# A change to a kernel

A Trainium2 kernel in Tile. Each change is traced through the code before it is run; then its result is given, and at the end why.

## The inputs

From the reference program:

~~~python
D_MODEL = 1024
BATCH = 1
SEQ = 512
DEPTH = 2
HEAD_DIM = 128
N_MEM_TOK = 256
MEM_HEADS = 4
MEM_W = MEM_HEADS * HEAD_DIM
A_GROUPS = ((128, 1), (512, 4), (2048, 16))
N_A_GROUPS = len(A_GROUPS)
A_HEADS = 8
A_W = A_HEADS * HEAD_DIM
B_Q_HEADS = 8
B_KV_HEADS = 2
B_GROUP = B_Q_HEADS // B_KV_HEADS
B_W = B_Q_HEADS * HEAD_DIM
B_KV_W = B_KV_HEADS * HEAD_DIM
MIX_W = A_W
BRANCH_W = MIX_W + MEM_W
IN_A = 3 * N_A_GROUPS * A_W + MEM_W + BRANCH_W
IN_B = B_W + 2 * B_KV_W + MEM_W + BRANCH_W
ROPE_THETA = 500000.0
ROT_DIM_A = HEAD_DIM // 4
AXIAL_THETA = 10000.0
GRID_W = 64
Q_BLOCK = 128
EPS = 1e-6
N_A = (DEPTH + 1) // 2
N_B = DEPTH // 2
kernel_name = 'hybrid_dilated_axial_gqa_encoder'
_drawn_inputs = setup_inputs
def setup_inputs(seed: int = 0) -> dict:
    key = jax.random.key(seed)
    ks = jax.random.split(key, 16)
    nrm = jax.random.normal
    f32 = jnp.float32
    return {
        'x': nrm(ks[0], (BATCH, SEQ, D_MODEL), f32),
        'mem': nrm(ks[1], (BATCH, N_MEM_TOK, D_MODEL), f32),
        'norm_g': 1.0 + 0.01 * nrm(ks[2], (DEPTH, D_MODEL), f32),
        'mem_norm_g': 1.0 + 0.01 * nrm(ks[3], (DEPTH, D_MODEL), f32),
        'w_mem_kv': nrm(ks[4], (DEPTH, D_MODEL, 2 * MEM_W), f32) * D_MODEL ** -0.5,
        'mem_qn_g': 1.0 + 0.01 * nrm(ks[5], (DEPTH, HEAD_DIM), f32),
        'mem_kn_g': 1.0 + 0.01 * nrm(ks[6], (DEPTH, HEAD_DIM), f32),
        'w_out': nrm(ks[7], (DEPTH, BRANCH_W, D_MODEL), f32) * BRANCH_W ** -0.5,
        'w_in_a': nrm(ks[8], (N_A, D_MODEL, IN_A), f32) * D_MODEL ** -0.5,
        'qn_a': 1.0 + 0.01 * nrm(ks[9], (N_A, N_A_GROUPS, HEAD_DIM), f32),
        'kn_a': 1.0 + 0.01 * nrm(ks[10], (N_A, N_A_GROUPS, HEAD_DIM), f32),
        'w_in_b': nrm(ks[11], (N_B, D_MODEL, IN_B), f32) * D_MODEL ** -0.5,
        'qn_b': 1.0 + 0.01 * nrm(ks[12], (N_B, HEAD_DIM), f32),
        'kn_b': 1.0 + 0.01 * nrm(ks[13], (N_B, HEAD_DIM), f32),
    }
def setup_inputs(seed=0):
    import zlib
    import numpy as np
    out = dict(_drawn_inputs(seed))
    spreads = {}
    factors = {'norm_g': 8.0,
     'mem_norm_g': 8.0,
     'mem_qn_g': 8.0,
     'mem_kn_g': 8.0,
     'qn_a': 8.0,
     'kn_a': 8.0,
     'qn_b': 8.0,
     'kn_b': 8.0}
    for name, (base, spread) in spreads.items():
        noise = np.random.default_rng([zlib.crc32(name.encode()), seed]).standard_normal(out[name].shape)
        drawn = base * np.exp(spread * noise) if base else spread * noise
        out[name] = __import__('jax').numpy.asarray(drawn.astype(out[name].dtype))
    for name, factor in factors.items():
        out[name] = (out[name] * factor).astype(out[name].dtype)
    return out
~~~

## The kernel

This version passes the check below. Parts that the changes do not touch are left out, as marked.

~~~python
import math
from contextlib import ExitStack
import numpy as np
import concourse.bass as bass
import concourse.tile as tile
from concourse import mybir
from concourse._compat import with_exitstack
F32 = mybir.dt.float32
F32R = mybir.dt.float32r
AF = mybir.ActivationFunctionType
ALU = mybir.AluOpType
AX = mybir.AxisListType
PSUM = bass.MemoryType.PSUM
DRAM = bass.MemoryType.DRAM
D, S, NM = 1024, 512, 256
# ... lines 16 to 32 stand in the diff
        except StopIteration:
            q.remove(t)
    def tick(self, bulk=None):
        self.slot += 1
        for t in list(self.urgent):
            if t[0] <= self.slot:
                self._step(self.urgent, t)
        n = bulk or BULK
        for t in self.bulk[:ACTIVE]:
# ... lines 42 to 47 stand in the diff
@with_exitstack
def trunk_kernel(ctx: ExitStack, tc: tile.TileContext, x, mem, wall, norm_g, mem_norm_g, gcol,
                 qn_a, kn_a, qn_b, kn_b, ident_d, mask_d, tab_a, tab_b, out):
    nc = tc.nc
    V, A, G, T = nc.vector, nc.scalar, nc.gpsimd, nc.tensor
    pool = ctx.enter_context(tc.tile_pool(name="pool", bufs=1))
    small = ctx.enter_context(tc.tile_pool(name="small", bufs=6))
    psum = ctx.enter_context(tc.tile_pool(name="psum", bufs=4, space=PSUM))
    dram = ctx.enter_context(tc.tile_pool(name="dram", bufs=4, space=DRAM))
    ctx.enter_context(tc.manual_schedule())
    drv = Driver()
    def big(dt=F32, name="big"):
# ... lines 60 to 67 stand in the diff
        return psum.tile([128, 512], F32, tag="at", name=name, bufs=4)
    def sm(n, name):
        return small.tile([128, n], F32, tag="sm%d" % n, name=name)
    def split(hi, lo, src, act=True):
        if act:
            A.copy(hi, src)
        else:
            V.tensor_copy(hi, src)
        V.tensor_tensor(lo, src, hi.bitcast(F32), ALU.subtract)
    def mm3(o, lh, ll, rh, rl, start, stop):
        T.matmul(o, lh, rh, start=start, stop=False, skip_group_check=True)
# ... lines 79 to 85 stand in the diff
        if i < n_pieces:
            count["dma"] += 1
# ... lines 88 to 102 stand in the diff
        r = []
        for _ in range(2):
            wh, wo = ready.pop(0)
            r += [(wh[:, k], wo[:, k]) for k in range(2)]
# ... lines 107 to 112 stand in the diff
                if pre:
                    pre(u, b)
# ... lines 115 to 127 stand in the diff
        e = sm(n, "mse")
        G.tensor_scalar(e, ss, EPS, None, ALU.add)
        G.tensor_tensor(r, e, half[:, 0:n], ALU.pow)
        return r
# ... lines 132 to 165 stand in the diff
        def group(w, u, b, p):
            for k in range(4):
                kk = 4 * u + k
                mm3(p, sels[b](act, 0, kk), sels[b](act, 1, kk), w[k][0], w[k][1], kk == 0, kk == 7)
        chunk(2, len(sels), group, evac, pre)
    def proj_e(act, evac):
        def group(w, u, b, p):
# ... lines 173 to 179 stand in the diff
        for j in range(n):
            jk = small.tile([128, 128], F32, tag="junk", name="junk", bufs=2)
            A.activation(jk, p[:, j * 128:(j + 1) * 128], AF.Square, scale=QS, accum_out=ss[:, j:j + 1])
        return rstd_of(ss, n)
    def head_mul(p, r, n=4):
        xn = s2(name="xn").rearrange("p (a b) -> p a b", a=4)
        V.tensor_tensor(xn[:, 0:n], p.rearrange("p (a b) -> p a b", a=4)[:, 0:n],
                        r[:, 0:n, None].to_broadcast([128, n, 128]), ALU.mult)
        return xn
    def transpose4(xn, n=4):
        p = at("qT")
        for j in range(n):
            T.transpose(p[:, j * 128:(j + 1) * 128], xn[:, j, :], ident)
        return p.rearrange("p (a b) -> p a b", a=4)
    gq_m = [gc[:, 6 + i:7 + i] for i in range(2)]
# ... lines 195 to 216 stand in the diff
            yield 1
            xn = head_mul(p, r)
# ... lines 219 to 232 stand in the diff
    def mem_q(layer, pre=None):
        qh = big(F32R, "qmh").rearrange("p (h t) -> p h t", h=4)
# ... lines 235 to 291 stand in the diff
            t = big(F32R, "y").rearrange("p (h a t) -> p h a t", h=2, a=2)
            yt += [(t[:, i, 0], t[:, i, 1]) for i in range(2)]
        def ev(b, p):
            t = s2(name="th")
# ... lines 296 to 306 stand in the diff
        for n in range(2):
            def group(w, u, b, p):
                cs = slice(b * 128, (b + 1) * 128)
                while any(ys[4 * u + k] is None for k in range(4)):
                    drv.tick()
                for k in range(4):
                    kk = 4 * u + k
                    mm3(p, ys[kk][0][:, cs], ys[kk][1][:, cs], w[k][0], w[k][1], kk == 0, kk == 11)
# ... lines 315 to 332 stand in the diff
    nc.sync.dma_start(mask, mask_d)
    nc.sync.dma_start(tabA, tab_a.rearrange("p (a b c d) -> p a b c d", a=2, b=2, c=4))
# ... lines 335 to 358 stand in the diff
                n1(3)
                n2(2)
            if b == 1:
                n3(2)
                n2(3)
            if b == 2:
                n3(3)
    def setup():
        V.tensor_scalar(gc[:, 0:3], gc[:, 0:3], QS, None, ALU.mult)
        V.tensor_scalar(gc[:, 6:8], gc[:, 6:8], QS, None, ALU.mult)
        V.memset(gc[0:32, 0:6], 1.0)
        V.tensor_scalar(grA[:, 0], grA[:, 0], QS, None, ALU.mult)
        yield 1
        for g in range(3):
            for qk in range(2):
                for cs_ in range(2):
                    G.tensor_tensor(ropeA[:, g, qk, cs_], tabA[:, min(g, 1), cs_],
                                    grA[:, qk, g, None, :].to_broadcast([128, 4, 32]), ALU.mult)
# ... lines 377 to 388 stand in the diff
    km, vm = mem_kv(0, M)
    om, oa = [], []
    drv.later(mem_attn(qmh, qml, km, vm, om), 3)
    def qk_chunk(g):
        t = big(name="qkT").rearrange("p (h t) -> p h t", h=4)
        def ev(b, p):
# ... lines 395 to 397 left out
            ta = small.tile([128, 4, 32], F32, tag="ta", name="ta", bufs=2)
            tb_ = small.tile([128, 4, 32], F32, tag="tb", name="tb", bufs=2)
            for i, (rt, cs_) in enumerate(((ta, 0), (tb_, 1))):
                for qk in range(2):
                    hs = slice(2 * qk, 2 * qk + 2)
                    G.tensor_tensor(rt[:, hs], xn[:, hs, 0:32],
                                    ropeA[:, g, qk, cs_, b, None, :].to_broadcast([128, 2, 32]), ALU.mult)
            yield 1
            V.tensor_tensor(xn[:, :, 0:16], ta[:, :, 0:16], tb_[:, :, 16:32], ALU.subtract)
            V.tensor_tensor(xn[:, :, 16:32], ta[:, :, 16:32], tb_[:, :, 0:16], ALU.add)
# ... lines 408 to 415 stand in the diff
        t = big(name="v").rearrange("p (b e) -> p b e", b=4)
        def ev(b, p):
# ... lines 418 to 426 stand in the diff
    def attn_a(qk, vs, hv):
        st = small.tile([128, 2, 2, 2, 4], F32, tag="st", name="st", bufs=2)
        prob = []
        todo = []
        def exps():
            for dst, o, j, b, c0, c1 in todo:
                A.activation(dst[:, b, c0:c1], dst[:, b, c0:c1], AF.Exp, bias=st[:, o, j, 0, b:b + 1],
                             scale=-1.0, accum_out=st[:, o, j, 1, b:b + 1])
            todo.clear()
        for j in range(2):
            pt = big(name="p").rearrange("p (o b k) -> p o b k", o=2, b=4)
            prob.append(pt)
            G.memset(pt[:, 0, 0, 0:64], 0.0)
            G.memset(pt[:, 0, 3, 192:256], 0.0)
            for o in range(2):
                dst = pt[:, o]
# ... lines 443 to 448 stand in the diff
                        if o == 0:
                            lo, hi = max(0, 128 * b - 64), min(S, 128 * b + 192)
                            c0 = lo - (128 * b - 64)
                            c1 = c0 + hi - lo
                            T.matmul(sp[:, i, c0:c1], qk[0][:, j, qs], qk[0][:, 2 + j, lo:hi],
                                     start=True, stop=True, skip_group_check=True)
                        else:
                            c0, c1 = 0, 256
# ... lines 457 to 465 stand in the diff
        exps()
        yield 1
        ds = dram.tile([S, 2, 4], F32, name="ds")
        nat_v = ds.rearrange("(b p) o s -> p b o s", b=4)
        str_v = ds.rearrange("(p b) o s -> p b o s", b=4)
        stp = small.tile([128, 2, 4, 4], F32, tag="stp", name="stp", bufs=2)
        oth = small.tile([128, 2, 4, 4], F32, tag="oth", name="oth", bufs=2)
        V.tensor_copy(stp, st.rearrange("p o j s b -> p o b (j s)"))
# ... lines 474 to 482 left out
        nm = sm(16, "nmM")
        V.tensor_tensor(nm, own[:, :, 0], oth_[:, :, 0], ALU.min)
        d = small.tile([128, 2, 16], F32, tag="d", name="d", bufs=2)
        V.tensor_tensor(d[:, 0], nm, own[:, :, 0], ALU.subtract)
        V.tensor_tensor(d[:, 1], nm, oth_[:, :, 0], ALU.subtract)
        e = small.tile([128, 2, 16], F32, tag="e", name="e", bufs=2)
        A.activation(e, d, AF.Exp)
        yield 1
        w = small.tile([128, 2, 16], F32, tag="w", name="w", bufs=2)
        V.tensor_tensor(w[:, 0], e[:, 0], own[:, :, 1], ALU.mult)
        V.tensor_tensor(w[:, 1], e[:, 1], oth_[:, :, 1], ALU.mult)
        dn = sm(16, "dn")
        V.tensor_tensor(dn, w[:, 0], w[:, 1], ALU.add)
        rd = sm(16, "rd")
        V.reciprocal(rd, dn)
        c = small.tile([128, 2, 4, 2], F32, tag="c", name="c", bufs=2)
        V.tensor_tensor(c.rearrange("p o b j -> p (o b j)"), e[:, 0], rd, ALU.mult)
        while len(vs) < 3:
# ... lines 501 to 503 left out
        pts, rs = {}, [osum("oa"), osum("oa")]
        for i in range(len(items) + 2):
            if i < len(items):
                j, o = items[i]
                pp = prob[j][:, o]
                for b in range(4):
                    c0, c1 = (64 if o == 0 and b == 0 else 0), (192 if o == 0 and b == 3 else 256)
                    V.tensor_scalar(pp[:, b, c0:c1], pp[:, b, c0:c1], c[:, o, b, j:j + 1], None, ALU.mult)
            if i >= 2:
                j, o = items[i - 2]
                hs = slice((hv + j) * 128, (hv + j + 1) * 128)
                oo = at("oo")
                for b in range(4):
                    cs = slice(b * 128, (b + 1) * 128)
# ... lines 518 to 528 stand in the diff
                pts[j, o] = []
                for k in range(2):
                    pt = at("pt")
# ... lines 532 to 541 stand in the diff
        vs = []
        for pr in range(2):
            qk = [qk_chunk(g) for g in range(3)]
            drv.later(attn_a(qk, vs, 2 * pr), 4)
            if pr == 0:
                for g in range(3):
                    vs.append(v_chunk(g))
    ys = [None] * 12
    gate_chunk(om, 0, ys, 0)
# ... lines 551 to 560 stand in the diff
    def load_x(src):
        def ld(i):
            n, b = divmod(i, 4)
            xr[i] = s2(name="xr")
            nc.sync.dma_start(xr[i], src[b * 128:(b + 1) * 128, n * 512:(n + 1) * 512])
        return ld
    ldx = load_x(x)
    def ev_o(n, b, p):
        i = 4 * n + b
        if i == 0:
            ldx(0)
            ldx(1)
# ... lines 573 to 593 stand in the diff
    qmh, qml = mem_q(1)
    om, ob = [], []
    drv.later(mem_attn(qmh, qml, km, vm, om), 3)
    ropeB = big(name="ropeB").rearrange("p (q c b e) -> p q c b e", q=2, c=2, b=4)
    tb_raw = s2(name="tbraw").rearrange("p (c b e) -> p c b e", c=2, b=4)
    nc.sync.dma_start(tb_raw, tab_b.rearrange("p (c b e) -> p c b e", c=2, b=4))
    grB = s2(name="grB")[:, 0:256].rearrange("p (a e) -> p a e", a=2)
    nc.sync.dma_start(grB[:, 0], qn_b.to_broadcast([128, 128]))
    nc.sync.dma_start(grB[:, 1], kn_b.to_broadcast([128, 128]))
    def setup_b():
        V.tensor_scalar(grB[:, 0], grB[:, 0], QS, None, ALU.mult)
        for qk in range(2):
            for cs_ in range(2):
                G.tensor_tensor(ropeB[:, qk, cs_].rearrange("p b (h e) -> p b h e", h=2),
                                tb_raw[:, cs_, :, None, :].to_broadcast([128, 4, 2, 64]),
                                grB[:, qk].rearrange("p (h e) -> p h e", h=2)[:, None].to_broadcast([128, 4, 2, 64]), ALU.mult)
        yield 1
    drv.spawn(setup_b(), 2)
    def rope_b(xn, n, qk, b):
        ta = s2(name="ta").rearrange("p (a b) -> p a b", a=4)
        sb = s2(name="sb").rearrange("p (a b) -> p a b", a=4)
        V.tensor_tensor(ta[:, 0:n], xn[:, 0:n], ropeB[:, qk, 0, b, None, :].to_broadcast([128, n, 128]), ALU.mult)
        G.tensor_tensor(sb[:, 0:n], xn[:, 0:n], ropeB[:, qk, 1, b, None, :].to_broadcast([128, n, 128]), ALU.mult)
        yield 1
        V.tensor_tensor(xn[:, 0:n, 0:64], ta[:, 0:n, 0:64], sb[:, 0:n, 64:128], ALU.subtract)
        V.tensor_tensor(xn[:, 0:n, 64:128], ta[:, 0:n, 64:128], sb[:, 0:n, 0:64], ALU.add)
# ... lines 620 to 677 stand in the diff
        def ev_q(b, p, qh=qh, ql=ql):
            r = head_sq(p)
            yield 1
            xn = head_mul(p, r)
# ... lines 682 to 694 stand in the diff
        if i == 0:
            ldx(0)
            ldx(1)
            yield 1
        if i + 2 < 8:
            ldx(i + 2)
        V.tensor_tensor(xr[i], p, xr[i], ALU.add)
        nc.scalar.dma_start(out[b * 128:(b + 1) * 128, n * 512:(n + 1) * 512], xr[i])
        yield 1
    out_proj(ys, ev_o2)
    drv.drain()
def _pieces(w):
    k = w.shape[0]
    return w.reshape(k // 256, 2, 128, 512).transpose(0, 2, 1, 3).reshape(k // 256, 128, 1024)
def _weights(w_in_a, w_in_b, w_mem_kv, w_out):
    wa, wb = w_in_a[0], w_in_b[0]
    out = []
    def cols(w, *starts, n=512):
        out.append(_pieces(np.concatenate([w[:, s:s + n] for s in starts], axis=1)))
    def w_o(w):
        for c in range(2):
            p = w[:, c * 512:(c + 1) * 512]
            out.append(_pieces(np.concatenate([p[1024:], p[:1024]], axis=0)))
# ... lines 718 to 720 left out
    for hf in range(2):
        for pr in range(2):
            for g in range(3):
                q0 = g * 1024 + (4 * hf + 2 * pr) * 128
                cols(wa, q0, 3072 + q0, n=256)
            if pr == 0:
# ... lines 727 to 729 left out
        cols(wa, s)
    w_o(w_out[0])
    cols(w_mem_kv[1], 0)
    cols(w_mem_kv[1], 512)
    cols(wb, 1536)
# ... lines 735 to 741 stand in the diff
def _constants():
    def inv(dim, theta):
        e = -np.arange(0, dim, 2, dtype=np.float32) / np.float32(dim)
        return (np.float64(theta) ** e.astype(np.float64)).astype(np.float32)
    pos = np.arange(S)
    ang = pos.astype(np.float32)[:, None] * inv(32, 500000.0)[None, :]
    tok = np.stack([np.arange(S).reshape(4, 128).T, np.arange(S).reshape(128, 4)], axis=1)
    a = ang[tok].astype(np.float64)
    tab_a = np.stack([np.cos(a), np.sin(a)], axis=2)
    tab_a = np.concatenate([tab_a, tab_a], axis=-1).astype(np.float32).reshape(128, 512)
    iv = inv(64, 10000.0)
    angb = np.concatenate([(pos // 64).astype(np.float32)[:, None] * iv, (pos % 64).astype(np.float32)[:, None] * iv], axis=1)
    b = angb[tok[:, 0]].astype(np.float64)
    tab_b = np.stack([np.cos(b), np.sin(b)], axis=1).astype(np.float32).reshape(128, 512)
# ... lines 756 to 759 left out
    ok_s = np.concatenate([np.abs(p - k) <= 64, (p - k) % 4 == 0], axis=1)
    mask = np.where(np.concatenate([ok_l, ok_s], axis=1), 0.0, -1e30).astype(np.float32)
    return np.eye(128, dtype=np.float32), mask, tab_a, tab_b
def _arrays(inputs):
    f = {k: np.asarray(v) for k, v in inputs.items()}
    ident, mask, tab_a, tab_b = _constants()
    gcol = np.stack([f["qn_a"][0, 0], f["qn_a"][0, 1], f["qn_a"][0, 2], f["kn_a"][0, 0], f["kn_a"][0, 1], f["kn_a"][0, 2],
                     f["mem_qn_g"][0], f["mem_qn_g"][1], f["mem_kn_g"][0], f["mem_kn_g"][1]], axis=1)
    return {
        "x": f["x"][0], "mem": f["mem"][0],
        "wall": _weights(f["w_in_a"], f["w_in_b"], f["w_mem_kv"], f["w_out"]),
        "norm_g": f["norm_g"], "mem_norm_g": f["mem_norm_g"], "gcol": np.ascontiguousarray(gcol),
        "qn_a": f["qn_a"], "kn_a": f["kn_a"], "qn_b": f["qn_b"], "kn_b": f["kn_b"],
        "ident": ident, "mask": mask, "tab_a": tab_a, "tab_b": tab_b,
    }
# ... lines 775 to 781 stand in the diff
        arrays[f"in_{name}_dram"] = a
        args.append(nc.dram_tensor(f"in_{name}_dram", a.shape, mybir.dt.from_np(a.dtype), kind="ExternalInput").ap())
    args.append(nc.dram_tensor("out_0_dram", (S, D), F32, kind="ExternalOutput").ap())
    with tile.TileContext(nc) as tc:
        trunk_kernel(tc, *args)
    r = _run(nc, [arrays], core_ids=[0])
    return r.results[0]["out_0_dram"].reshape(1, S, D)
~~~

## The check

Each version is built for the chip and then run in the instruction-level simulator with its race detector on. The run must end, and the outputs must be finite and agree with the reference within bounds. A version can fail by a data race, a semaphore race, a deadlock, NaN or inf, wrong values, a read of memory that it has not written, or a refusal by the build. The simulator fills memory that was never written with NaN and refuses most reads of bytes that still belong to an earlier tile. Tile gives a tile its slot at its first write; tiles of one tag take their slots in the order in which the code first writes them, while other ready work may be reordered; a deadlock over slots is found when the kernel is built.

## Change 1, to the kernel above

~~~diff
--- before.py
+++ after.py
@@ -16,17 +16,20 @@
 EPS = 1e-6
 QS = 128 ** -0.5
 TCKW = {}
-NBIG, NS2, NWL = 14, 9, 3
+NBIG, NS2, NWL, SCRATCH = 10, 10, 3, 4096
 BULK, ACTIVE = 2, 1
 class Driver:
     def __init__(self):
         self.slot = 0
         self.urgent = []
         self.bulk = []
+        self.after = []
     def spawn(self, gen, delay=0):
         self.urgent.append([self.slot + delay, gen])
     def later(self, gen, delay=0):
         self.bulk.append([self.slot + delay, gen])
+    def late(self, f):
+        self.after.append(f)
     def _step(self, q, t):
         try:
             t[0] = self.slot + max(1, next(t[1]))
@@ -42,6 +45,9 @@
             if n and t[0] <= self.slot:
                 self._step(self.bulk, t)
                 n -= 1
+        for f in self.after:
+            f()
+        self.after = []
     def drain(self):
         while self.urgent or self.bulk:
             self.tick(ACTIVE)
@@ -60,8 +66,8 @@
         return pool.tile([128, 2048], dt, tag="big", name=name, bufs=NBIG)
     def s2(dt=F32, name="s2"):
         return pool.tile([128, 512], dt, tag="s2", name=name, bufs=NS2)
-    def osum(name):
-        return pool.tile([128, S], F32, tag="osum", name=name, bufs=12)
+    def osum(name, dt=F32):
+        return pool.tile([128, S], dt, tag="osum", name=name, bufs=12)
     def pj(name="pj"):
         return psum.tile([128, 512], F32, tag="pj", name=name, bufs=4)
     def at(name="at"):
@@ -79,7 +85,7 @@
         T.matmul(o, lh, rl, start=False, stop=False, skip_group_check=True)
         T.matmul(o, ll, rh, start=False, stop=stop, skip_group_check=True)
     n_pieces = wall.shape[0]
-    landed, ready = [], []
+    landed, half_split, ready = [], [], []
     count = {"dma": 0, "split": 0}
     def w_dma():
         i = count["dma"]
@@ -88,15 +94,18 @@
             wl = pool.tile([128, 1024], F32, tag="wl", name="wl", bufs=NWL)
             nc.sync.dma_start(wl, wall[i])
             landed.append(wl)
-    def w_split():
+    def w_hi():
         if count["split"] < n_pieces:
             count["split"] += 1
             wl = landed.pop(0)
             wh = pool.tile([128, 2, 512], F32R, tag="wh", name="wh", bufs=4)
             wo = pool.tile([128, 2, 512], F32R, tag="wo", name="wo", bufs=4)
-            fl = wh.rearrange("p a b -> p (a b)")
-            A.copy(fl, wl)
-            V.tensor_tensor(wo.rearrange("p a b -> p (a b)"), wl, fl.bitcast(F32), ALU.subtract)
+            A.copy(wh.rearrange("p a b -> p (a b)"), wl)
+            half_split.append((wl, wh, wo))
+    def w_lo():
+        if half_split:
+            wl, wh, wo = half_split.pop(0)
+            V.tensor_tensor(wo.rearrange("p a b -> p (a b)"), wl, wh.rearrange("p a b -> p (a b)").bitcast(F32), ALU.subtract)
             ready.append((wh, wo))
             w_dma()
     def w_unit():
@@ -107,6 +116,7 @@
         return r
     def chunk(units, nb, group, evac, pre=None):
         ps = [None] * nb
+        steps = {4: [[w_hi], [w_hi, w_lo], [w_lo], []], 2: [[w_hi, w_hi, w_lo], [w_lo]]}
         for u in range(units):
             w = w_unit()
             for b in range(nb):
@@ -115,13 +125,10 @@
                 if u == 0:
                     ps[b] = pj()
                 group(w, u, b, ps[b])
-                if nb == 4:
-                    if b in (0, 1):
-                        w_split()
-                else:
-                    w_split()
+                for f in steps[nb][b]:
+                    f()
                 if u == units - 1:
-                    drv.spawn(evac(b, ps[b]), 1)
+                    drv.spawn(evac(b, ps[b]), 2)
                 drv.tick()
     def rstd_of(ss, n):
         r = sm(n, "rstd")
@@ -132,34 +139,41 @@
     ident = pool.tile([128, 128], F32, name="ident")
     mask = pool.tile([128, 512], F32, name="mask")
     gc = pool.tile([128, 10], F32, name="gc")
+    ropeA = pool.tile([128, 3, 2, 2, 4, 32], F32, name="ropeA")
     half = pool.tile([128, 8], F32, name="half")
     V.memset(half, -0.5)
     class Act:
-        def __init__(self, n, name):
-            per = 2048 // n
-            self.tiles = [[big(F32R, name).rearrange("p (k t) -> p k t", t=n) for _ in range(8 // per)] for _ in range(2)]
-            self.part = [[t[:, k] for t in ts for k in range(per)] for ts in self.tiles]
-            self.per = per
+        def __init__(self, tiles):
+            self.tiles = tiles
+            self.part = [[t[:, k] for t in ts for k in range(t.shape[1])] for ts in tiles]
         def block(self, part, j, cs):
-            k = 4 * j
-            return self.tiles[part][k // self.per][:, k % self.per:k % self.per + 4, cs]
+            ts = self.tiles[part]
+            per = ts[0].shape[1]
+            return ts[4 * j // per][:, 4 * j % per:4 * j % per + 4, cs]
+    def act_x():
+        return Act([[pool.tile([128, 4, S + 64], F32R, tag="h", name="h", bufs=4) for _ in range(2)] for _ in range(2)])
+    def act_m():
+        return Act([[big(F32R, "mT").rearrange("p (k t) -> p k t", k=8)] for _ in range(2)])
     def norm_1(xb):
-        ss = sm(1, "ss")
-        xg = big(name="xg")[:, 0:1024]
-        A.activation(xg, xb, AF.Square, scale=1.0 / 32.0, accum_out=ss)
-        return xg, rstd_of(ss, 1)
-    def norm_2(xb, xg, r, row):
-        V.scalar_tensor_tensor(xg, xb, r, row, ALU.mult, ALU.mult)
-    def norm_3(xg, dst, c0, j):
+        ss = sm(2, "ss")
+        for j in range(2):
+            A.activation(at("sq"), xb[j], AF.Square, scale=1.0 / 32.0, accum_out=ss[:, j:j + 1])
+        r, e = sm(1, "rstd"), sm(1, "mse")
+        G.tensor_tensor(e, ss[:, 0:1], ss[:, 1:2], ALU.add)
+        return rstd_of(e, 1)
+    def norm_2(xb, r, row):
+        for j in range(2):
+            V.scalar_tensor_tensor(xb[j], xb[j], r, row[:, j * 512:(j + 1) * 512], ALU.mult, ALU.mult)
+    def norm_3(xb, dst, c0, j):
         p = at("xT")
         for k in range(4):
-            T.transpose(p[:, k * 128:(k + 1) * 128], xg[:, (4 * j + k) * 128:(4 * j + k + 1) * 128], ident)
+            T.transpose(p[:, k * 128:(k + 1) * 128], xb[j][:, k * 128:(k + 1) * 128], ident)
         cs = slice(c0, c0 + 128)
         split(dst.block(0, j, cs), dst.block(1, j, cs), p.rearrange("p (k t) -> p k t", k=4))
     def nat(b):
         return lambda act, p, k: act.part[p][k][:, b * 128:(b + 1) * 128]
     def strided(c):
-        return lambda act, p, k: act.part[p][k].rearrange("p (a c) -> p a c", c=4)[:, :, c]
+        return lambda act, p, k: act.part[p][k][:, 0:S].rearrange("p (a c) -> p a c", c=4)[:, :, c]
     NAT = [nat(b) for b in range(4)]
     STR = [strided(b) for b in range(4)]
     def proj_t(act, sels, evac, pre=None):
@@ -173,7 +187,7 @@
             cs = slice(b * 128, (b + 1) * 128)
             for k in range(4):
                 kk = 4 * u + k
-                mm3(p, w[k][0][:, cs], w[k][1][:, cs], act.part[0][kk], act.part[1][kk], kk == 0, kk == 7)
+                mm3(p, w[k][0][:, cs], w[k][1][:, cs], act.part[0][kk][:, 0:S], act.part[1][kk][:, 0:S], kk == 0, kk == 7)
         chunk(2, 4, group, evac)
     def head_sq(p, n=4):
         ss = sm(n, "hss")
@@ -195,22 +209,20 @@
     gk_m = [gc[:, 8 + i:9 + i] for i in range(2)]
     def mem_norm(M, row, layer):
         nc.sync.dma_start(row, mem_norm_g[layer:layer + 1, :].to_broadcast([128, D]))
-        t = big(name="m").rearrange("p (b d) -> p b d", b=2)
-        for b in range(2):
-            nc.sync.dma_start(t[:, b], mem[b * 128:(b + 1) * 128, :])
-        yield 3
-        n = [norm_1(t[:, b]) for b in range(2)]
-        yield 1
-        for b in range(2):
-            norm_2(t[:, b], *n[b], row)
-        yield 1
+        t = [[osum("m") for _ in range(2)] for _ in range(2)]
         for b in range(2):
             for j in range(2):
-                norm_3(n[b][0], M, b * 128, j)
-            yield 1
-    def scaled_split(hi, lo, q, g):
-        A.activation(hi, q, AF.Copy, scale=g)
-        V.scalar_tensor_tensor(lo, q, g, hi.bitcast(F32), ALU.mult, ALU.subtract)
+                nc.sync.dma_start(t[b][j], mem[b * 128:(b + 1) * 128, j * 512:(j + 1) * 512])
+        yield 3
+        n = [norm_1(t[b]) for b in range(2)]
+        yield 1
+        for b in range(2):
+            norm_2(t[b], n[b], row)
+        yield 1
+        for b in range(2):
+            for j in range(2):
+                norm_3(t[b], M, b * 128, j)
+            yield 1
     def ev_norm_t(dst, gain):
         def ev(b, p):
             r = head_sq(p)
@@ -219,14 +231,17 @@
             yield 1
             q = transpose4(xn)
             cs = slice(b * 128, (b + 1) * 128)
-            scaled_split(dst[0][:, :, cs], dst[1][:, :, cs], q, gain)
+            drv.late(lambda: A.activation(dst[0][:, :, cs], q, AF.Copy, scale=gain))
+            yield 1
+            V.scalar_tensor_tensor(dst[1][:, :, cs], q, gain, dst[0][:, :, cs].bitcast(F32), ALU.mult, ALU.subtract)
         return ev
     def mem_kv(layer, M):
         kt_ = big(F32R, "kmT").rearrange("p (a h t) -> p a h t", a=2, h=4)
         vt_ = big(F32R, "vm").rearrange("p (a b e) -> p a b e", a=2, b=2)
         def ev_v(b, p):
-            split(vt_[:, 0, b], vt_[:, 1, b], p)
-            yield 1
+            A.copy(vt_[:, 0, b], p)
+            yield 1
+            V.tensor_tensor(vt_[:, 1, b], p, vt_[:, 0, b].bitcast(F32), ALU.subtract)
         proj_t(M, NAT[:2], ev_norm_t((kt_[:, 0], kt_[:, 1]), gk_m[layer]))
         proj_t(M, NAT[:2], ev_v)
         return kt_, vt_
@@ -235,57 +250,66 @@
         ql = big(F32R, "qml").rearrange("p (h t) -> p h t", h=4)
         proj_t(H, NAT, ev_norm_t((qh, ql), gq_m[layer]), pre)
         return qh, ql
-    def pipeline(n, stages):
-        for t in range(n + len(stages) - 1):
-            for k in reversed(range(len(stages))):
+    def pipeline(n, *stages):
+        last = max(k for k, _, _ in stages)
+        for t in range(n + last):
+            for k, f, late in stages:
                 if 0 <= t - k < n:
-                    stages[k](t - k)
+                    if late:
+                        drv.late(lambda f=f, i=t - k: f(i))
+                    else:
+                        f(t - k)
             yield 1
     def mem_attn(qh, ql, km, vm, res):
-        pr, pts = {}, {}
-        def s0(i):
+        sc, pr, pts, tp, oo = {}, {}, {}, {}, {}
+        def score(i):
             h, b2 = divmod(i, 2)
-            sp = at("sm").rearrange("p (b k) -> p b k", b=2)
-            nm, den = sm(2, "nmm"), sm(2, "denm")
+            sp = sc[i] = at("sm").rearrange("p (b k) -> p b k", b=2)
             for j in range(2):
                 cs = slice((2 * b2 + j) * 128, (2 * b2 + j + 1) * 128)
                 mm3(sp[:, j, :], qh[:, h, cs], ql[:, h, cs], km[:, 0, h, :], km[:, 1, h, :], True, True)
-            V.tensor_reduce(nm, sp, axis=AX.X, op=ALU.max, negate=True)
-            pp = s2(name="pm").rearrange("p (b k) -> p b k", b=2)
+        def top(i):
+            pr[i] = (sm(2, "nmm"), sm(2, "denm"), s2(name="pm").rearrange("p (b k) -> p b k", b=2))
+            V.tensor_reduce(pr[i][0], sc[i], axis=AX.X, op=ALU.max, negate=True)
+        def exps(i):
+            nm, den, pp = pr[i]
+            sp = sc.pop(i)
             for j in range(2):
                 A.activation(pp[:, j], sp[:, j], AF.Exp, bias=nm[:, j:j + 1], accum_out=den[:, j:j + 1])
-            pr[i] = pp, den
-        def s1(i):
-            pp, den = pr[i]
+        def scale(i):
+            _, den, pp = pr[i]
             rd = sm(2, "rdm")
             V.reciprocal(rd, den)
             for j in range(2):
                 V.tensor_scalar(pp[:, j], pp[:, j], rd[:, j:j + 1], None, ALU.mult)
-        def s2_(i):
-            h, b2 = divmod(i, 2)
-            pp = pr.pop(i)[0]
-            if b2 == 0:
-                pts[h] = [[s2(F32R, "pmT") for _ in range(2)] for _ in range(2)]
-            pt = at("pmt").rearrange("p (k q) -> p k q", k=2)
+        def turn(i):
+            pp = pr.pop(i)[2]
+            pts[i] = [osum("pmT", F32R).rearrange("p (k q) -> p k q", k=2) for _ in range(2)]
+            pt = tp[i] = at("pmt").rearrange("p (k q) -> p k q", k=2)
             for k in range(2):
                 for j in range(2):
                     T.transpose(pt[:, k, j * 128:(j + 1) * 128], pp[:, j, k * 128:(k + 1) * 128], ident)
-            for k in range(2):
-                cs = slice(b2 * 256, b2 * 256 + 256)
-                split(pts[h][k][0][:, cs], pts[h][k][1][:, cs], pt[:, k, :])
-        def s3(i):
+        def hi(i):
+            A.copy(pts[i][0], tp[i])
+        def lo(i):
+            V.tensor_tensor(pts[i][1], tp.pop(i), pts[i][0].bitcast(F32), ALU.subtract)
+        def pv(i):
             h, b2 = divmod(i, 2)
+            p = pts.pop(i)
             if b2 == 0:
-                return
-            p = pts.pop(h)
-            o = at("om")
+                oo[h] = at("om")
             for k in range(2):
                 hs = slice(h * 128, (h + 1) * 128)
-                mm3(o, vm[:, 0, k, hs], vm[:, 1, k, hs], p[k][0], p[k][1], k == 0, k == 1)
-            os = osum("om")
-            A.copy(os, o)
-            res.append(os)
-        yield from pipeline(8, [s0, s1, s2_, s3])
+                mm3(oo[h][:, b2 * 256:b2 * 256 + 256], vm[:, 0, k, hs], vm[:, 1, k, hs], p[0][:, k], p[1][:, k],
+                    k == 0, k == 1)
+        def out_(i):
+            h, b2 = divmod(i, 2)
+            if b2:
+                os = osum("om")
+                A.copy(os, oo.pop(h))
+                res.append(os)
+        yield from pipeline(8, (0, score, 0), (4, pv, 0), (3, turn, 0), (2, scale, 0), (1, exps, 0),
+                            (0, top, 1), (3, hi, 1), (3, lo, 1), (4, out_, 1))
     def gate_chunk(os, first, ys, at_):
         yt = []
         for _ in range(2):
@@ -296,11 +320,13 @@
             A.activation(t, p, AF.Tanh, scale=0.5)
             yield 1
             V.scalar_tensor_tensor(t, t, 1.0, p, ALU.add, ALU.mult)
-            while len(os) <= first + b:
+            while len(os) < first + 4:
                 yield 1
             V.scalar_tensor_tensor(t, t, 0.5, os[first + b], ALU.mult, ALU.mult)
             yield 1
-            split(yt[b][0], yt[b][1], t)
+            A.copy(yt[b][0], t)
+            yield 1
+            V.tensor_tensor(yt[b][1], t, yt[b][0].bitcast(F32), ALU.subtract)
             ys[at_ + b] = yt[b]
         proj_e(H, ev)
     def out_proj(ys, evac):
@@ -315,18 +341,17 @@
             chunk(3, 4, group, lambda b, p, n=n: evac(n, b, p))
     xt = []
     rows = big(name="nrow").rearrange("p (b d) -> p b d", b=2)
-    for t2 in range(2):
-        t = big(name="x").rearrange("p (b d) -> p b d", b=2)
-        for i in range(2):
-            tb = 2 * t2 + i
-            nc.sync.dma_start(t[:, i], x[tb * 128:(tb + 1) * 128, :])
-            if tb == 0:
-                nc.scalar.dma_start(rows[:, 0], norm_g[0:1, :].to_broadcast([128, D]))
-                nc.scalar.dma_start(ident, ident_d)
-            if tb == 1:
-                w_dma()
-                w_dma()
-            xt.append(t[:, i])
+    for tb in range(4):
+        t = [osum("x") for _ in range(2)]
+        for j in range(2):
+            nc.sync.dma_start(t[j], x[tb * 128:(tb + 1) * 128, j * 512:(j + 1) * 512])
+        if tb == 0:
+            nc.scalar.dma_start(rows[:, 0], norm_g[0:1, :].to_broadcast([128, D]))
+            nc.scalar.dma_start(ident, ident_d)
+        if tb == 1:
+            w_dma()
+            w_dma()
+        xt.append(t)
     tabA = s2(name="tabA").rearrange("p (a b c d) -> p a b c d", a=2, b=2, c=4)
     grA = s2(name="grA")[:, 0:192].rearrange("p (a b c) -> p a b c", a=2, b=3)
     nc.sync.dma_start(gc, gcol)
@@ -335,24 +360,26 @@
     nc.sync.dma_start(grA[:, 0], qn_a[0:1, :, 0:32].to_broadcast([128, 3, 32]))
     nc.sync.dma_start(grA[:, 1], kn_a[0:1, :, 0:32].to_broadcast([128, 3, 32]))
     w_dma()
-    H = Act(S, "h")
+    H = act_x()
     nst = {}
     def n1(tb):
         nst[tb] = norm_1(xt[tb])
     def n2(tb):
-        norm_2(xt[tb], *nst[tb], rows[:, 0])
+        norm_2(xt[tb], nst[tb], rows[:, 0])
     def n3(tb):
         for j in range(2):
-            norm_3(nst[tb][0], H, tb * 128, j)
+            norm_3(xt[tb], H, tb * 128, j)
     n1(0)
     n1(1)
     n2(0)
     n3(0)
-    w_split()
+    w_hi()
+    w_lo()
     n1(2)
     n2(1)
     n3(1)
-    w_split()
+    w_hi()
+    w_lo()
     def pre(u, b):
         if u == 0:
             if b == 0:
@@ -377,12 +404,9 @@
             yield 1
         for p in range(2):
             for j in range(2):
-                V.tensor_copy(vw[:, p, 4 * j:4 * j + 4, 0:64], H.block(p, j, slice(448, 512)).bitcast(F32))
-                V.tensor_copy(vw[:, p, 4 * j:4 * j + 4, 64:128], H.block(p, j, slice(0, 64)).bitcast(F32))
-            yield 1
-    ropeA = big(name="ropeA")[:, 0:1536].rearrange("p (g q c b e) -> p g q c b e", g=3, q=2, c=2, b=4)
-    vw = big(F32R, "vw").rearrange("p (a k t) -> p a k t", a=2, k=8)
-    M = Act(NM, "mT")
+                V.tensor_copy(H.block(p, j, slice(S, S + 64)), H.block(p, j, slice(0, 64)).bitcast(F32))
+            yield 1
+    M = act_m()
     drv.spawn(mem_norm(M, rows[:, 1], 0), 1)
     drv.spawn(setup(), 4)
     qmh, qml = mem_q(0, pre)
@@ -408,8 +432,8 @@
             yield 1
             q = transpose4(xn)
             cs = slice(b * 128, (b + 1) * 128)
-            A.activation(t[:, 0:2, cs], q[:, 0:2], AF.Copy, scale=gc[:, g:g + 1])
-            V.tensor_scalar(t[:, 2:4, cs], q[:, 2:4], gc[:, 3 + g:4 + g], None, ALU.mult)
+            drv.late(lambda: A.activation(t[:, 0:2, cs], q[:, 0:2], AF.Copy, scale=gc[:, g:g + 1]))
+            drv.late(lambda: V.tensor_scalar(t[:, 2:4, cs], q[:, 2:4], gc[:, 3 + g:4 + g], None, ALU.mult))
         proj_t(H, NAT if g == 0 else STR, ev)
         return t
     def v_chunk(g):
@@ -418,9 +442,8 @@
             A.copy(t[:, b], p)
             yield 1
         def sel(b):
-            if b:
-                return lambda act, p, k: act.part[p][k][:, 128 * b - 64:128 * b + 64]
-            return lambda act, p, k: vw[:, p, k]
+            c0 = (128 * b - 64) % S
+            return lambda act, p, k: act.part[p][k][:, c0:c0 + 128]
         proj_t(H, [sel(b) for b in range(4)] if g == 0 else STR, ev)
         return t
     MB = 3.0e38
@@ -443,6 +466,7 @@
                 new = []
                 for b2 in range(2):
                     sp = at("sa").rearrange("p (b k) -> p b k", b=2)
+                    mine = []
                     for i in range(2):
                         b = 2 * b2 + i
                         qs = slice(b * 128, (b + 1) * 128)
@@ -457,9 +481,13 @@
                             for gg in range(2):
                                 T.matmul(sp[:, i, gg * 128:(gg + 1) * 128], qk[1 + gg][:, j, qs],
                                          qk[1 + gg][:, 2 + j, qs], start=True, stop=True, skip_group_check=True)
-                        V.tensor_tensor_reduce(dst[:, b, c0:c1], sp[:, i, c0:c1], mask[:, o * 256 + c0:o * 256 + c1],
-                                               -1.0, MB, ALU.add, ALU.min, st[:, o, j, 0, b:b + 1])
-                        new.append((dst, o, j, b, c0, c1))
+                        mine.append((dst, o, j, b, c0, c1))
+                    def top(mine=mine, sp=sp, dst=dst, o=o, j=j):
+                        for i, (_, _, _, b, c0, c1) in enumerate(mine):
+                            V.tensor_tensor_reduce(dst[:, b, c0:c1], sp[:, i, c0:c1], mask[:, o * 256 + c0:o * 256 + c1],
+                                                   -1.0, MB, ALU.add, ALU.min, st[:, o, j, 0, b:b + 1])
+                    drv.late(top)
+                    new += mine
                 exps()
                 todo += new
                 yield 1
@@ -518,11 +546,13 @@
                     for k in range(2):
                         lhs = vs[0][:, (b + k) % 4, hs] if o == 0 else vs[1 + k][:, b, hs]
                         T.matmul(oo[:, cs], lhs, pts[j, o][k][:, cs], start=(k == 0), stop=(k == 1), skip_group_check=True)
-                if o:
-                    A.copy(rs[j].rearrange("p (a b) -> p a b", b=4), oo.rearrange("p (b a) -> p a b", b=4))
-                else:
-                    V.tensor_tensor(rs[j], oo, rs[j], ALU.add)
-                    oa.append(rs[j])
+                def comb(j=j, o=o, oo=oo):
+                    if o:
+                        A.copy(rs[j].rearrange("p (a b) -> p a b", b=4), oo.rearrange("p (b a) -> p a b", b=4))
+                    else:
+                        V.tensor_tensor(rs[j], oo, rs[j], ALU.add)
+                        oa.append(rs[j])
+                drv.late(comb)
             if 1 <= i <= len(items):
                 j, o = items[i - 1]
                 pp = prob[j][:, o]
@@ -532,10 +562,7 @@
                     for b in range(4):
                         T.transpose(pt[:, b * 128:(b + 1) * 128], pp[:, b, k * 128:(k + 1) * 128], ident)
                     r = s2(name="pT")
-                    if k == 0:
-                        A.copy(r, pt)
-                    else:
-                        V.tensor_copy(r, pt)
+                    drv.late(lambda r=r, pt=pt, k=k: A.copy(r, pt) if k == 0 else V.tensor_copy(r, pt))
                     pts[j, o].append(r)
             yield 1
     for hf in range(2):
@@ -551,10 +578,7 @@
     gate_chunk(oa, 0, ys, 4)
     gate_chunk(oa, 4, ys, 8)
     x1d = dram.tile([S, D], F32, name="x1d", bufs=1)
-    x1 = []
-    for _ in range(2):
-        t = big(name="x1").rearrange("p (b d) -> p b d", b=2)
-        x1 += [t[:, 0], t[:, 1]]
+    x1 = [[None, None] for _ in range(4)]
     rows = big(name="nrow").rearrange("p (b d) -> p b d", b=2)
     nc.sync.dma_start(rows[:, 0], norm_g[1:2, :].to_broadcast([128, D]))
     xr = {}
@@ -573,21 +597,20 @@
             yield 1
         if i + 2 < 8:
             ldx(i + 2)
-        cs = slice(n * 512, (n + 1) * 512)
-        V.tensor_tensor(x1[b][:, cs], p, xr[i], ALU.add)
-        nc.sync.dma_start(x1d[b * 128:(b + 1) * 128, cs], x1[b][:, cs])
+        x1[b][n] = osum("x1")
+        V.tensor_tensor(x1[b][n], p, xr[i], ALU.add)
+        yield 1
+        nc.sync.dma_start(x1d[b * 128:(b + 1) * 128, n * 512:(n + 1) * 512], x1[b][n])
         if n:
-            xg, r = norm_1(x1[b])
-            yield 1
-            norm_2(x1[b], xg, r, rows[:, 0])
+            r = norm_1(x1[b])
+            yield 1
+            norm_2(x1[b], r, rows[:, 0])
             yield 1
             for j in range(2):
-                norm_3(xg, H2, b * 128, j)
-        else:
-            yield 1
-    M = Act(NM, "mT")
+                norm_3(x1[b], H2, b * 128, j)
+    M = act_m()
     drv.spawn(mem_norm(M, rows[:, 1], 1), 8)
-    H2 = Act(S, "h")
+    H2 = act_x()
     out_proj(ys, ev_o)
     H = H2
     km, vm = mem_kv(1, M)
@@ -620,58 +643,74 @@
         yield 1
     kbT = big(F32R, "kbT").rearrange("p (a h t) -> p a h t", a=2, h=2)
     vb = big(F32R, "vb").rearrange("p (a b e) -> p a b e", a=2, b=4)
+    def late_split(hi, lo, src):
+        drv.late(lambda: A.copy(hi, src))
+        yield 1
+        V.tensor_tensor(lo, src, hi.bitcast(F32), ALU.subtract)
     def ev_kv(b, p):
         r = head_sq(p, 2)
-        split(vb[:, 0, b], vb[:, 1, b], p[:, 256:512])
+        A.copy(vb[:, 0, b], p[:, 256:512])
         yield 1
         xn = head_mul(p, r, 2)
+        V.tensor_tensor(vb[:, 1, b], p[:, 256:512], vb[:, 0, b].bitcast(F32), ALU.subtract)
         yield from rope_b(xn, 2, 1, b)
         q = transpose4(xn, 2)
         cs = slice(b * 128, (b + 1) * 128)
-        split(kbT[:, 0, :, cs], kbT[:, 1, :, cs], q[:, 0:2])
+        yield from late_split(kbT[:, 0, :, cs], kbT[:, 1, :, cs], q[:, 0:2])
     proj_t(H, NAT, ev_kv)
-    def attn_b(qh, ql, kvh):
-        pr, pts, rs = {}, {}, {}
-        def s0(i):
+    qs_b = []
+    def attn_b():
+        sc, pr, pts, tp, rs, oo = {}, {}, {}, {}, {}, {}
+        def score(i):
             h, b = divmod(i, 4)
+            qh, ql = qs_b[h // 4]
             cs = slice(b * 128, (b + 1) * 128)
-            sp = at("sb")
-            mm3(sp, qh[:, h, cs], ql[:, h, cs], kbT[:, 0, kvh], kbT[:, 1, kvh], True, True)
-            nm, den = sm(1, "nmb"), sm(1, "denb")
-            V.tensor_reduce(nm, sp, axis=AX.X, op=ALU.max, negate=True)
-            pp = s2(name="pb")
-            A.activation(pp, sp, AF.Exp, bias=nm, accum_out=den)
-            pr[i] = pp, den
-        def s1(i):
-            pp, den = pr[i]
+            sc[i] = at("sb")
+            mm3(sc[i], qh[:, h % 4, cs], ql[:, h % 4, cs], kbT[:, 0, h // 4], kbT[:, 1, h // 4], True, True)
+        def top(i):
+            pr[i] = sm(1, "nmb"), sm(1, "denb"), s2(name="pb")
+            V.tensor_reduce(pr[i][0], sc[i], axis=AX.X, op=ALU.max, negate=True)
+        def exps(i):
+            nm, den, pp = pr[i]
+            A.activation(pp, sc.pop(i), AF.Exp, bias=nm, accum_out=den)
+        def scale(i):
+            _, den, pp = pr[i]
             rd = sm(1, "rdb")
             V.reciprocal(rd, den)
             V.tensor_scalar(pp, pp, rd, None, ALU.mult)
-        def s2_(i):
+        def turn(i):
             b2, j = divmod(i, 2)
-            pp = pr.pop(i)[0]
+            pp = pr.pop(i)[2]
             if j == 0:
                 pts[b2] = big(F32R, "pbT").rearrange("p (a k q) -> p a k q", a=2, k=4)
-            pt = at("ptb").rearrange("p (k q) -> p k q", k=4)
+            tp[i] = at("ptb").rearrange("p (k q) -> p k q", k=4)
             for k in range(4):
-                T.transpose(pt[:, k, :], pp[:, k * 128:(k + 1) * 128], ident)
+                T.transpose(tp[i][:, k, :], pp[:, k * 128:(k + 1) * 128], ident)
+        def hi(i):
+            b2, j = divmod(i, 2)
+            A.copy(pts[b2][:, 0, :, j * 128:(j + 1) * 128], tp[i])
+        def lo(i):
+            b2, j = divmod(i, 2)
             qs = slice(j * 128, (j + 1) * 128)
-            split(pts[b2][:, 0, :, qs], pts[b2][:, 1, :, qs], pt)
-        def s3(i):
+            V.tensor_tensor(pts[b2][:, 1, :, qs], tp.pop(i), pts[b2][:, 0, :, qs].bitcast(F32), ALU.subtract)
+        def pv(i):
             h, b = divmod(i, 4)
-            if b % 2 == 0:
-                return
-            pT = pts.pop(i // 2)
+            if b % 2:
+                pT = pts.pop(i // 2)
+                o = oo[i] = at("ob")[:, 0:256]
+                es = slice(h // 4 * 128, h // 4 * 128 + 128)
+                for k in range(4):
+                    mm3(o, vb[:, 0, k, es], vb[:, 1, k, es], pT[:, 0, k], pT[:, 1, k], k == 0, k == 3)
+        def out_(i):
+            h, b = divmod(i, 4)
             if b == 1:
                 rs[h] = osum("ob")
-            o = at("ob")[:, 0:256]
-            es = slice(kvh * 128, (kvh + 1) * 128)
-            for k in range(4):
-                mm3(o, vb[:, 0, k, es], vb[:, 1, k, es], pT[:, 0, k], pT[:, 1, k], k == 0, k == 3)
-            A.copy(rs[h][:, (b - 1) * 128:(b + 1) * 128], o)
+            if b % 2:
+                A.copy(rs[h][:, (b - 1) * 128:(b + 1) * 128], oo.pop(i))
             if b == 3:
                 ob.append(rs[h])
-        yield from pipeline(16, [s0, s1, s2_, s3])
+        yield from pipeline(32, (0, score, 0), (4, pv, 0), (3, turn, 0), (2, scale, 0), (1, exps, 0),
+                            (0, top, 1), (3, hi, 1), (3, lo, 1), (4, out_, 1))
     for kvh in range(2):
         qh = big(F32R, "qbh").rearrange("p (h t) -> p h t", h=4)
         ql = big(F32R, "qbl").rearrange("p (h t) -> p h t", h=4)
@@ -682,13 +721,15 @@
             yield from rope_b(xn, 4, 0, b)
             q = transpose4(xn)
             cs = slice(b * 128, (b + 1) * 128)
-            split(qh[:, :, cs], ql[:, :, cs], q)
+            yield from late_split(qh[:, :, cs], ql[:, :, cs], q)
         proj_t(H, NAT, ev_q)
-        drv.later(attn_b(qh, ql, kvh), 5)
+        qs_b.append((qh, ql))
+        if kvh == 0:
+            drv.later(attn_b(), 5)
     ys = [None] * 12
+    gate_chunk(om, 0, ys, 0)
     gate_chunk(ob, 0, ys, 4)
     gate_chunk(ob, 4, ys, 8)
-    gate_chunk(om, 0, ys, 0)
     ldx = load_x(x1d)
     def ev_o2(n, b, p):
         i = 4 * n + b
@@ -735,7 +776,7 @@
     cols(wb, 1024)
     cols(wb, 0)
     cols(wb, 512)
-    for s in (2048, 2048 + 512, 2048 + 1024):
+    for s in (2048 + 1024, 2048, 2048 + 512):
         cols(wb, s)
     w_o(w_out[1])
     return np.ascontiguousarray(np.concatenate(out, axis=0))
@@ -775,7 +816,7 @@
 def kernel(**inputs):
     import concourse.bacc as _bacc
     from concourse.bass_utils import run_bass_kernel_spmd as _run
-    nc = _bacc.Bacc("TRN2", target_bir_lowering=False, num_devices=1)
+    nc = _bacc.Bacc("TRN2", target_bir_lowering=False, num_devices=1, dynamic_dma_scratch_size=SCRATCH)
     arrays, args = {}, []
     for name, a in _arrays(inputs).items():
         a = np.ascontiguousarray(a)
~~~

### Trace

1. The hunks in order.
 - Constants: `big` 14 to 10 slots, `s2` 9 to 10, DMA scratch 4096.
 - Driver: an `after` list, run at each tick's end.
 - `osum` takes a dtype.
 - Weight split becomes `w_hi`/`w_lo` (tags wl, wh, wo).
 - `chunk`: a step table, evacuation delay 1 to 2 (tag pj).
 - `Act`: tag h, four `[128, 4, 576]` tiles. M uses two `big`. `ropeA` gets its own tile, `vw` goes away.
 - Norms use two 512-column `osum` halves and `at("sq")`.
 - `ev_norm_t`, `ev_v`, gates, `late_split`: the low part comes a tick later.
 - `mem_attn`, `attn_b`: five-stage pipelines with late functions.
 - `attn_a`: late `top`, `comb`, copies.
 - `x1` goes to `osum`.
 - Gates of layer 1 and their weight columns are reordered.

2. Space in bytes per partition. `big` falls by 4*8192 = 32768. `s2` adds 2048, h adds 4*4*576*4 = 36864, `ropeA` adds 3*2*2*4*32*4 = 6144. Net: +12288. The Trainium skill's SBUF page puts a 16 KiB descriptor scratch beside the usable space; the scratch goes from 16384 to 4096, which gives back 12288. The sums are equal, and `sm1`/`sm2` were tags already, so the total fits as before.

3. Is a late write emitted before its reader? `tick` runs urgent, bulk, then `after`. In `ev_norm_t` the ACT write of `dst[0]` is late at tick t, and the subtract follows `yield 1`, at t+1. Every `drain` tick also runs `after`. Lambdas that outlive a loop variable bind it (`f=f, i=t - k`, `r=r, pt=pt, k=k`). Closed.

4. Do the consumers start too early with delay 2? Let the last block be spawned at slot s. For qk the steps fall at s+2, s+3, s+4, then transposes and late copies at s+5. `drv.later(attn_a, 4)` is registered at s+1 and starts at s+5. Its first step has o=0 and reads `qk[0]`, complete long before; o=1 reads `qk[2]` at s+6. Lines 395 to 397 are left out; three steps are assumed from the printed yields. In layer 1 `mem_attn` starts at s+4. Score 0 reads blocks 0 and 1, whose low parts end at s+3. Score 1 at s+5 reads block 3, whose low part is urgent in that same tick and so precedes bulk. `attn_b` is due at s+6, when the last low part is emitted first. `qs_b[1]` is wanted at i=16, long after its append. The margin is thin but closed.

5. Weights. Preamble: three `w_dma`, two hi/lo pairs, so ready 2, landed 3. With nb=4: b0 hi (landed 2), b1 hi (1) then lo (2), b2 lo (3). With nb=2: hi, hi, lo, then lo: 3, 1, 2, 3. `ready` holds two again before each `w_unit`. The wh slots are two in use plus two new = 4, and the older pair's last matmul is emitted earlier. The last pieces skip through `if half_split` and the count test.

6. pj slots. Evacuation b is spawned at s, and its last PSUM read is at s+3 at the latest (`head_mul`, gate multiply, `ev_v` low part, `ev_o` add for i=0 after its extra yield). The next chunk's b comes at s+4. For nb=2 chunks four tiles cover two chunks, and the following chunk's b2 comes at s'+4, when b1's second step has been emitted. No cycle.

7. `at` slots, 4. In `mem_attn` step t: q of the urgent evacuation, sc[t-1], sc[t], oo and the turn tile are five. Can `turn` wait for ever? sc[t-1] is released by `exps(t-1)` on ACT, which needs only `top(t-1)` of the previous tick. No ACT or Vector instruction ahead of it reads the turn tile, since `hi`/`lo` are late. TensorE waits, ACT frees a slot. In `attn_a` it is q, oo and two pt = 4, or q and two sp = 3.

8. `big` slots, 10. Layer 0: rows, M 2, qm 2, km and vm make 7; later v 3, qk 3, p 2 and one new qk make 9; at the tail y 4, v 3, p 2 and nrow make 10, and `mem_norm`, which writes `mT`, starts eight ticks later, after the last `attn_a` by its printed steps. Lines 474 to 482 are left out, so its exact length is unseen; the y tiles of the last gate wait for it. Layer 1: kbT, vb, qb pairs 4, one pbT and y 2 are 9. pbT stays at one since `pv` precedes `turn`. Before ob0's y 2 arrive (its gate is released at slot 41 from the end of `mem_q`), score 15 at 36 has released the first qb pair. Moving the om gate first lets it use finished results.

9. `osum`, 12: x 8 + m 4 = 12 at the start; om 4 + oa 8 = 12; x1 8 + m 4 = 12. x1 begins after u=2, which waits for all ys, so every oa was read. pmT adds 2 while om is below 4. `s2`: gate th 4 plus pT 4, or th 4 plus pb 3, under 10. The new `len(os) < first + 4` holds at most one gate's four: the ob0 gate is released at slot 41, ob4's th begin at 46.

10. Operands and values. `norm_1` sums both halves' Square at 1/32, giving the mean over 1024. `at("sq")` is a 4-byte ACT write to PSUM, and GpSimd reads only `ss` in SBUF. The unused `r` there is never written or read. `sel(0)` has c0 = 448 and reads to 576; the setup copies columns 0:64 into 512:576, well before the first `v_chunk`. For M `block` gives tile 0, rows 4:8 at j=1; for H tile 1, rows 0:4. `[:, 0:S]` keeps the strided view at 512.

11. Does the second column half of `oo[h]` harm the first? The Trainium skill's PSUM page says `first_mm` clears bits, not data, over the bank. The b2=0 group has both k done in one `pv`, before b2=1 starts; the sums stay.

12. Weight order: gate columns 2048+1024 come first, matching `gate_chunk(om, 0, ys, 0)` first. `w_o` puts rows 1024: first, matching ys 0 to 3. H2: block 3 is filled at s+5, and `mem_q(1)` starts after eight `mem_kv` ticks, s+9. The M of layer 1 is filled within the 24 output ticks.

13. No fault was found. The riskiest new access is score 1 of layer 1's `mem_attn` reading block 3 of `ql`, closed by urgent work running before bulk in `tick`. Left uncertain: slot tightness in `big`, `osum` and `at` under the builder. The forecast is a pass.

Verdict before the run: it passes the check (chance of passing: 79 in 100).

### Result

The version passed the check.

## Why change 1 passed

A near version deadlocked:

~~~text
DeadlockException: Deadlock detected!
Tile pbT_9120 (needed by I-9135, InstTensorCopy from kernel.py::689) is waiting for a slot of tag 'big' of pool 'pool' (bufs=10); all of that tag's slots are held by kbT_6974, pbT_9030, qbh_7687, qbl_7688, vb_6975, y_7973, y_7974, y_8368, y_8679, y_8680.
Tile wl_9285 (needed by I-9286, InstDMACopy from kernel.py::95) is waiting for a slot of tag 'wl' (without tag= or offset=, a tile's tag is its name) of pool 'pool' (bufs=3); all of that tag's slots are held by wl_8862, wl_9113, wl_9150.
[cut]
~~~

From that version to this one (the hunks that bear on the fault; 4 others are left out):

~~~diff
--- before.py
+++ after.py
@@ -321,5 +321,5 @@
             yield 1
             V.scalar_tensor_tensor(t, t, 1.0, p, ALU.add, ALU.mult)
-            while len(os) <= first + b:
+            while len(os) < first + 4:
                 yield 1
             V.scalar_tensor_tensor(t, t, 0.5, os[first + b], ALU.mult, ALU.mult)
@@ -708,6 +710,6 @@
             if b == 3:
                 ob.append(rs[h])
-        yield from pipeline(16, (0, score, 0), (3, turn, 0), (5, pv, 0), (4, lo, 0), (2, scale, 0), (1, exps, 0),
-                            (0, top, 1), (3, hi, 1), (5, out_, 1))
+        yield from pipeline(32, (0, score, 0), (4, pv, 0), (3, turn, 0), (2, scale, 0), (1, exps, 0),
+                            (0, top, 1), (3, hi, 1), (3, lo, 1), (4, out_, 1))
     for kvh in range(2):
         qh = big(F32R, "qbh").rearrange("p (h t) -> p h t", h=4)
@@ -722,9 +724,11 @@
             yield from late_split(qh[:, :, cs], ql[:, :, cs], q)
         proj_t(H, NAT, ev_q)
-        drv.later(attn_b(qh, ql, kvh), 5)
+        qs_b.append((qh, ql))
+        if kvh == 0:
+            drv.later(attn_b(), 5)
     ys = [None] * 12
+    gate_chunk(om, 0, ys, 0)
     gate_chunk(ob, 0, ys, 4)
     gate_chunk(ob, 4, ys, 8)
-    gate_chunk(om, 0, ys, 0)
     ldx = load_x(x1d)
     def ev_o2(n, b, p):
~~~

The place that could break most easily is tag `big` in layer 1, with 10 slots. The y tiles are read again for `out_proj`'s second column half, so they stay held while attention runs.

The near version's message lists ten holders: `kbT`, `vb`, `qbh`, `qbl`, one `pbT` and five `y`. A second `pbT` is the eleventh. There `turn` ran at stage 3 and `pv` at 5: for the pair (i, i+1), `pv` comes at t = i+6, but the next `pbT` is wanted at i+5, so two are live. `len(os) <= first + b` let the ob4 gate take a y tile before all its heads were done, and the om gate, placed last, likely added two more (mapping by tile number).

In this version `(4, pv, 0), (3, turn, 0)` puts both at t = i+5 with `pv` listed first, so the tile's last reader is issued before the next tile is written. `while len(os) < first + 4:` keeps the ob4 gate's y tiles unwritten until `attn_b` has produced all eight heads. That leaves kbT, vb, one q pair, one pbT and four y: 9 of 10. The rule, slots held until the last access (here a read), fits the holders in the message. Which edit alone would suffice was not run.

On a chip. No chip run of this version is shown, and a pass in the simulator leaves that open.

The trace in hindsight. The forecast was right. Step 8 decided it: "pbT stays at one since `pv` precedes `turn`" is exactly what the near version lacked. Its count of 9 (kbT, vb, four qb, pbT, two y) and its slots 36 (score 15) and 41 (the ob0 gate's release) recount correctly. It did not count the ob4 gate's y tiles; step 9 used the new gate wait for `s2` only, although that wait also bounds `big`. No step is found false. Steps 4 and 8 rested partly on left-out lines 395 to 397 and 474 to 482. The pass settles the doubt over `big`, `osum` and `at` slots in the builder.

To carry over. When a change moves pipeline stages or gate order in a pool with fixed slots, count each tag's live tiles at the tick where the new tile is first written, noting whether the old tile's last reader is issued before it and which waiting consumers already hold tiles.
